# A change to a kernel

A Trainium2 kernel in raw Bass. Each change is traced through the code before it is run; then its result is given, and at the end why.

## The inputs

From the reference program:

~~~python
D_MODEL = 1024
BATCH = 1
SEQ = 1024
DEPTH = 2
NUM_MIXERS = 3
HEAD_DIM = 128
D_INNER = 2 * D_MODEL
MEM_HEADS = 4
MEM_LEN = 256
MIX_HEADS = D_INNER // HEAD_DIM - MEM_HEADS
A_KV_HEADS = MIX_HEADS // 3
A_GROUP = MIX_HEADS // A_KV_HEADS
A_WINDOW = 128
B_GROUPS = ((128, 1), (512, 4), (2048, 16))
NA_ROWS = 8
NA_COLS = 16
GRID_W = 64
ROPE_THETA = 500000.0
ROPE_DIMS = HEAD_DIM // 4
LN_EPS = 1e-5
ALPHA = (2 * DEPTH) ** 0.25
BETA = (8 * DEPTH) ** -0.25
NEG_INF = -1e30
N_A = len(range(0, DEPTH, NUM_MIXERS))
N_B = len(range(1, DEPTH, NUM_MIXERS))
N_C = len(range(2, DEPTH, NUM_MIXERS))
SPLIT_A = (MIX_HEADS * HEAD_DIM, A_KV_HEADS * HEAD_DIM, A_KV_HEADS * HEAD_DIM, MEM_HEADS * HEAD_DIM, D_INNER)
SPLIT_B = (len(B_GROUPS) * MIX_HEADS * HEAD_DIM, MIX_HEADS * HEAD_DIM, MIX_HEADS * HEAD_DIM, MEM_HEADS * HEAD_DIM, D_INNER)
SPLIT_C = (MIX_HEADS * HEAD_DIM, MIX_HEADS * HEAD_DIM, MIX_HEADS * HEAD_DIM, MEM_HEADS * HEAD_DIM, D_INNER)
def setup_inputs(seed: int = 0) -> dict:
    key = jax.random.key(seed)
    ks = jax.random.split(key, 12)
    nrm = jax.random.normal
    f32 = jnp.float32
    x = nrm(ks[0], (BATCH, SEQ, D_MODEL), f32)
    mem = nrm(ks[1], (BATCH, MEM_LEN, D_MODEL), f32)
    w_in_a = nrm(ks[2], (N_A, D_MODEL, sum(SPLIT_A)), f32) * D_MODEL ** -0.5
    sink_a = nrm(ks[3], (N_A, MIX_HEADS), f32)
    w_in_b = nrm(ks[4], (N_B, D_MODEL, sum(SPLIT_B)), f32) * D_MODEL ** -0.5
    w_in_c = nrm(ks[5], (N_C, D_MODEL, sum(SPLIT_C)), f32) * D_MODEL ** -0.5
    rpb_c = nrm(ks[6], (N_C, MIX_HEADS, 2 * NA_ROWS - 1, 2 * NA_COLS - 1), f32) * 0.1
    w_mkv = nrm(ks[7], (DEPTH, D_MODEL, 2 * MEM_HEADS * HEAD_DIM), f32) * D_MODEL ** -0.5
    w_out = nrm(ks[8], (DEPTH, D_INNER, D_MODEL), f32) * (D_INNER ** -0.5 * BETA)
    ln_g = 1.0 + 0.05 * nrm(ks[9], (DEPTH, D_MODEL), f32)
    ln_b = 0.02 * nrm(ks[10], (DEPTH, D_MODEL), f32)
    return {"x": x, "mem": mem, "w_in_a": w_in_a, "sink_a": sink_a, "w_in_b": w_in_b,
            "w_in_c": w_in_c, "rpb_c": rpb_c, "w_mkv": w_mkv, "w_out": w_out,
            "ln_g": ln_g, "ln_b": ln_b}
def setup_inputs(seed=0):
    import zlib
    import numpy as np
    out = dict(_drawn_inputs(seed))
    spreads = {}
    factors = {'mem': 3.847, 'sink_a': 8.0, 'w_mkv': 3.595}
    for name, (base, spread) in spreads.items():
        noise = np.random.default_rng([zlib.crc32(name.encode()), seed]).standard_normal(out[name].shape)
        drawn = base * np.exp(spread * noise) if base else spread * noise
        out[name] = __import__('jax').numpy.asarray(drawn.astype(out[name].dtype))
    for name, factor in factors.items():
        out[name] = (out[name] * factor).astype(out[name].dtype)
    return out
~~~

## The kernel

This version passes the check below. Parts that the changes do not touch are left out, as marked.

~~~python
from contextlib import ExitStack
import numpy as np
import concourse.bass as bass
from concourse import mybir
F32 = mybir.dt.float32
F32R = mybir.dt.float32r
ALU = mybir.AluOpType
ACT = mybir.ActivationFunctionType
P = 128
D = 1024
L = 1024
MEM = 256
DH = 128
HEADS = 12
# ... lines 15 to 27 left out
TILES = L // P
# ... lines 29 to 42 left out
STEPS = 4 * PRODUCTS
PAIRS = (20, 40)
FIRST_PAIR = (0, 20)
# ... lines 46 to 73 left out
def stage_of(g, j):
    layer = layer_of(g)
    return LAYER_STAGE[layer] + PRODUCTS * (g - FIRST_PAIR[layer]) + j
def load_of(g, m):
    layer = layer_of(g)
    return LAYER_LOAD[layer] + 4 * (g - FIRST_PAIR[layer]) + m
def last_stage(load):
    if load < MKV_STAGES:
        return load
    for layer in range(DEPTH):
        if load < OUT_LOAD[layer]:
            g, m = divmod(load - LAYER_LOAD[layer], 4)
            return stage_of(g + FIRST_PAIR[layer], (4, 6, 4, 5)[m])
# ... lines 87 to 91 left out
class Dest:
    def __init__(self, buf, kind, rot=0, order=1):
        self.buf, self.kind, self.rot, self.order = buf, kind, rot, order
        self.rope = kind in ("k", "q")
        self.factor = -SCALE if kind in ("q", "m") else 1.0
    def pieces(self, h):
        first = h * HALF
        if self.order > 1 or first >= self.rot:
            return [(first - self.rot, first, HALF)]
        return [(0, self.rot, HALF - self.rot), (L - self.rot, 0, self.rot)]
    def views(self, h, parts=P):
        buf = self.buf[0:parts, :]
        if self.order > 1:
            d, n = self.order, HALF // self.order
            return [(buf.rearrange("p (r n) -> p r n", r=d)[:, :, h * n:(h + 1) * n],
# ... lines 107 to 109 left out
        return [(buf[:, at:at + n], taker(t - h * HALF, n)) for at, t, n in self.pieces(h)]
class Pair:
    def __init__(self, g, first, second, columns):
        self.g, self.dests, self.columns = g, (first, second), columns
        self.ropes = []
        gates = [e for e in range(2) if self.dests[e].kind == "g"]
# ... lines 116 to 121 left out
class Job:
    def __init__(self, start, tiles, order, values, out, group=0, sink=None, whole=True, stat=0,
                 needs=(), rows=None, gap=2):
        self.gap = gap
        self.start, self.tiles, self.order, self.values, self.out = start, tiles, order, values, out
        self.group, self.sink, self.whole, self.stat = group, sink, whole, stat
        self.needs, self.rows = dict(needs), rows
        self.number = 0
        halves = [t // 4 for t in order]
# ... lines 131 to 137 left out
def encoder(nc, x, mem, w_in_a, sink_a, w_in_b, w_mkv, w_out, ln_g, ln_b,
            rope_cos, rope_sin, mask_a, mask_b, mask_w, mask_b2, identity, out):
    ctx = ExitStack()
    with ctx:
# ... lines 142 to 175 left out
        work = sb("work", [P, WORDS])
# ... lines 177 to 200 left out
        b_q = [at(14336, L), at(0, L), at(1024, L)]
# ... lines 202 to 206 left out
        b_o = [None, at(11264, L), at(12288, L)]
# ... lines 208 to 238 left out
        r5_done = sem("r5_done")
        r2_done = sem("r2_done")
        c12_done = sem("c12_done")
        c22_done = sem("c22_done")
# ... lines 243 to 269 left out
        s_ready = sem("s_ready")
        s_free = sem("s_free")
# ... lines 272 to 330 left out
        for i in range(HEADS):
            add_pair(w_in_b[0], b_col(0, i), Dest(b_q[0], "q", rot=W_B),
                     b_col(1, i), Dest(b_q[1], "q", rot=4 * W_B))
            pairs[-1].ropes = later + [(1, 1, 57), (1, 0, 61)]
            add_pair(w_in_b[0], B_K + i * DH, Dest(b_k, "k", order=4), B_V + i * DH, Dest(b_v, "v"))
            pairs[-1].ropes = soon
            q = Dest(b_q[2], "q", order=16)
# ... lines 338 to 342 left out
        mq_b = [b_vbuf[0], b_q[0], b_q[1], b_k]
        add_pair(w_in_b[0], B_MQ + DH, Dest(mq_b[1], "m"), B_MQ + 2 * DH, Dest(mq_b[2], "m"))
        add_pair(w_in_b[0], B_MQ + 3 * DH, Dest(mq_b[3], "m"), B_G + (HEADS - 1) * DH, gate_b)
        mg_b = [b_q[2], b_k16, b_vbuf[2], b_gate]
# ... lines 347 to 350 left out
        def step_at(layer, pair, s):
            return STEPS * pair + s
        def pair_at(layer, T, offset):
# ... lines 354 to 356 left out
            return pairs[FIRST_PAIR[layer] + n]
# ... lines 358 to 361 left out
        for layer in range(DEPTH):
            for g in range(FIRST_PAIR[layer], FIRST_PAIR[layer] + PAIRS[layer]):
                T0 = step_at(layer, g - FIRST_PAIR[layer], 0)
# ... lines 365 to 374 left out
        def ready(g, e, h):
            if pairs[g].dests[e].rope:
                return rope_done, rope_no[g, e, h] + 1
            return landed(g, e, h)
        def a_tiles(q, k):
            tiles = []
            for t in range(TILES):
                lo, hi = max(t - 1, 0), min(t + 2, TILES)
                m0 = (lo - t + 1) * P
                tiles.append((q[:, t * P:(t + 1) * P], k[:, lo * P:hi * P], (hi - lo) * P,
                              m_a[:, m0:m0 + (hi - lo) * P],
                              [(b, (b - lo) * P) for b in range(lo, hi)]))
            return tiles
        def mem_tiles(q, k, zero):
            return [(q[:, t * P:(t + 1) * P], k, MEM, zero, [(0, 0), (1, P)])
                    for t in range(TILES)]
        def b_tiles(g):
            q, tiles = b_q[g], []
            kd = b_k.rearrange("p (r n) -> p r n", r=4)
            if g == 0:
                for t in range(TILES - 1):
                    tiles.append((q[:, t * P:(t + 1) * P], kd[:, :, 32 * t:32 * t + 64], 2 * P, m_b,
                                  [(t, 0), (t + 1, P)]))
                ends = b_k.rearrange("p (r t n) -> p r t n", r=4, t=TILES)[:, :, 0:TILES:TILES - 1, :]
                tiles.append((q[:, L - P:L], ends, 2 * P, m_w, [(0, 0), (TILES - 1, P)]))
            elif g == 1:
                qd = dilated(q, 4)
                for r in range(4):
                    for e, m in enumerate((m_b, m_w)):
                        tiles.append((qd[:, r, e * P:(e + 1) * P], kd[:, r, :], 2 * P, m,
                                      [(2 * r, 0), (2 * r + 1, P)]))
            else:
                for t in range(TILES):
                    cols = slice(t * P, (t + 1) * P)
                    tiles.append((q[:, cols], b_k16[:, cols], P, m_b2, [(t, 0)]))
            return tiles
        def chunks_of(v):
            return lambda c: v[:, c * P:(c + 1) * P]
        jobs, outcomes, fills = ([], []), ([], []), ({}, {})
        stores, store_done = {name: 0 for name in stored}, {}
        def add_job(layer, pair, s, **kw):
            job = Job(step_at(layer, pair, s), **kw)
            jobs[layer].append(job)
            return job
        def add_outcome(layer, number, o, gate, gate_pair, e, t1, t0, t_store, name, head=None):
            stores[name] += 1
            store_done[layer, number] = stored[name], 16 * stores[name]
            outcomes[layer].append((number, o, gate, gate_pair, e, {1: t1, 0: t0}, t_store, name,
                                    head))
        def free(name):
            return [(stored[name], 16 * stores[name])] if stores[name] else []
        A_ORDER = (5, 6, 7, 4, 3, 2, 1, 0)
        MEM_ORDER = (4, 5, 6, 7, 0, 1, 2, 3)
        for u in range(KV):
            for j in range(GROUP):
                h, gk, gq = u * GROUP + j, 4 * u, 4 * u + 1 + j
                job = add_job(0, 4 * u + 2 + j, 2, tiles=a_tiles(a_q[h % 2], a_k[u % 2]),
                              order=A_ORDER, values=chunks_of(a_vbuf), out=a_o[j], sink=h,
                              stat=h % 3, gap=3,
                              needs={0: [ready(gk, 0, 0), ready(gq, 0, 1)], 4: [ready(gq, 0, 0)]})
                job.free = free(f"o{j}")
                gp = 4 * u + (2, 3, 5)[j] if h < HEADS - 1 else 4 * KV
                T0 = step_at(0, gp, 0)
                add_outcome(0, h, a_o[j], a_gate, gp, 1, T0 + 35, T0 + 36, T0 + 37, f"o{j}")
            first = step_at(0, 4 * u + 2, 0)
            here = [(c22_done, 4 * u + 1), (c21_done, 4 * u + 1)]
            tiles_v = [a_v[:, t * P:(t + 1) * P] for t in range(TILES)]
            fills[0][first] = (here, tiles_v[0:4], a_vbuf, 0)
            fills[0][first + 1] = (here, tiles_v[4:8], a_vbuf, HALF)
        for i, (pair, s) in enumerate(((17, 2), (17, 18), (18, 6), (19, 2))):
            gq = (1, 16, 17, 18)[i]
            e = 1 if i == 0 else 0
            kv, name = a_kv[i % 2], f"o{i % 3}"
            job = add_job(0, pair, s, tiles=mem_tiles(mq_a[i], kv[:, 0:MEM], m_0), order=MEM_ORDER,
                          values=chunks_of(kv[:, MEM:2 * MEM]), out=a_o[i % 3], stat=3,
                          needs={0: [ready(gq, e, 1), (mem_kv_in[i], 16)], 4: [ready(gq, e, 0)]})
            job.free = free(name)
            T0 = step_at(0, (17, 18, 19, 19)[i], 0)
            t1, t0 = (T0 + 31, T0 + 32) if i != 2 else (T0 + 26, T0 + 28)
            add_outcome(0, HEADS + i, a_o[i % 3], a_k[0] if i == 2 else a_gate,
                        (17, 18, 19, 19)[i], 0 if i == 2 else 1, t1, t0, max(t0, t1) + 1, name)
        stores_after = [dict(stores)]
        F = FIRST_PAIR[1]
        for i in range(HEADS):
            pa, pb, pc = F + 3 * i, F + 3 * i + 1, F + 3 * i + 2
            parity = i % 2
            name = "o0" if parity == 0 else "o3"
            after = [(mixed, 10 * i)] if i else []
            job = add_job(1, 3 * i + 2, 2, tiles=b_tiles(0), order=(4, 5, 6, 3, 2, 1, 0, 7),
                          values=chunks_of(b_vbuf[0]), out=b_o0[parity], group=0, whole=False,
# ... lines 465 to 473 stand in the diff
                          values=chunks_of(b_vbuf[2]), rows=(rows_16_in, 32 * (i + 1)),
                          out=b_o[2], group=2, whole=False, stat=2,
                          gap=3 if i < HEADS - 1 else 2,
                          needs={0: [ready(pc, 0, 0), (k16_done, i + 1)]})
            job.free = after
            T0 = step_at(1, 3 * i + 5, 0)
            gp = (F + 3 * i + 5, 1) if i < HEADS - 1 else (F + 37, 1)
            add_outcome(1, i, b_o0[parity], b_gate, gp[0], gp[1], T0 + 44, T0 + 34, T0 + 45, name, i)
            T0 = step_at(1, 3 * i + 2, 0)
            tiles_v = [b_v[:, t * P:(t + 1) * P] for t in range(TILES)]
            fills[1][T0 + 3] = ([(c22_done, pb + 1)], tiles_v[4:8], b_vbuf[0], HALF)
            fills[1][T0 + 4] = ([(c21_done, pb + 1)], tiles_v[0:4], b_vbuf[0], 0)
        kv_b = [b_v[:, 0:HALF], b_vbuf[1][:, 0:HALF], b_vbuf[1][:, HALF:], turned]
        o_b = [(b_o0[0], "o0"), (b_vbuf[0], "vb0"), (b_q[0], "q0"), (b_o0[0], "o0")]
        for i, (pair, s) in enumerate(((37, 18), (38, 6), (38, 22), (39, 10))):
            gq, e = ((None, 0), (F + 36, 0), (F + 36, 1), (F + 37, 0))[i]
            kv, (o, name) = kv_b[i], o_b[i]
            needs = {0: [(mem_kv_in[i], 32)]}
            if i == 0:
                needs[0].append((mq_in, 16))
            else:
                needs[0].append(ready(gq, e, 1))
                needs[4] = [ready(gq, e, 0)]
            job = add_job(1, pair, s, tiles=mem_tiles(mq_b[i], kv[:, 0:MEM], m_b), order=MEM_ORDER,
                          values=chunks_of(kv[:, MEM:2 * MEM]), out=o, stat=3, needs=needs)
            job.free = free(name)
            T0 = step_at(1, (38, 38, 39, 39)[i], 0)
            t1, t0 = ((T0 + 28, T0 + 29), (T0 + 32, T0 + 36), (T0 + 28, T0 + 29),
                      (T0 + 33, T0 + 35))[i]
            add_outcome(1, HEADS + i, o, mg_b[i], F + (38, 38, 39, 39)[i], (0, 1, 0, 1)[i], t1, t0,
                        t0 + 1, name)
        stores_after.append(dict(stores))
        tile_no, x_no, y_no, job_no = {}, {}, {}, 0
        def stat_time(i):
            return step_at(1, 3 * i + 4, 27 if i < HEADS - 1 else 22)
        stats_at = {stat_time(i): i for i in range(HEADS)}
        y_at = ({}, {})
        for layer in range(DEPTH):
            for number, o, gate, gp, e, times, t_store, name, head in outcomes[layer]:
                for h in range(2):
                    assert times[h] not in y_at[layer]
                    y_at[layer][times[h]] = (number, h)
        x_total = 0
        def tile_at(layer, T, lag):
            for job in jobs[layer]:
                n, odd = divmod(T - lag - job.start, job.gap)
                if not odd and 0 <= n < TILES:
                    return job, n
            return None
        for layer in range(DEPTH):
            for job in jobs[layer]:
                job.number, job_no = job_no, job_no + 1
            for T in steps(layer):
                if T in fills[layer]:
                    x_no[layer, T, "fill"], x_total = x_total, x_total + 1
                due = tile_at(layer, T, LAG_T)
                if due is not None:
                    x_no[layer, T, "tile"], x_total = x_total, x_total + 1
                if layer == 1 and T in stats_at:
                    x_no[layer, T, "stat"], x_total = x_total, x_total + 1
                if T in y_at[layer]:
                    y_no[(layer,) + y_at[layer][T]] = len(y_no)
        def tile_count(job, n):
            return job.number * TILES + n
        def norm_count(job, n):
            earlier = 3 * HEADS if job.number > HEADS + MEM_HEADS else 0
            return tile_count(job, n) - earlier * TILES
        def soft_rows_of(i):
            return (r5 if i < HEADS - 1 else turned)[0:3 * TILES, 0:2 * P].rearrange(
                "p (a n) -> p a n", a=2)
        def turned_views(dest, h):
            b = turned[0:ROPE, :]
            if dest.order > 1:
                return [(b.rearrange("p (r n) -> p r n", r=dest.order), dest.views(h, ROPE)[0][1])]
            return [(take(b), take) for _, take in dest.views(h, ROPE)]
        def y_ready(layer, number):
            return max(y_no[layer, number, h] for h in range(2)) + 1
        def x_of_tile(layer, job, n):
            return x_no[layer, job.start + job.gap * n + LAG_T, "tile"]
        def products(layer):
            return STEPS * PAIRS[layer]
        def s_view(layer, b, n, sink=False):
# ... lines 556 to 558 left out
        def p_view(layer, b, n, sink=False):
# ... lines 560 to 563 left out
        def source(n):
            for layer in range(DEPTH):
                j = n - LAYER_STAGE[layer]
                if 0 <= j < PRODUCTS * PAIRS[layer]:
                    g, j = FIRST_PAIR[layer] + j // PRODUCTS, j % PRODUCTS
# ... lines 569 to 582 left out
        def pair_product(n):
            for layer in range(DEPTH):
                j = n - LAYER_STAGE[layer]
                if 0 <= j < PRODUCTS * PAIRS[layer]:
                    return FIRST_PAIR[layer] + j // PRODUCTS, j % PRODUCTS
# ... lines 588 to 647 left out
        def is_late(n):
            piece = out_piece(n)
            return piece is not None and piece[2] in LATE
# ... lines 651 to 673 left out
        def _(sp):
# ... lines 675 to 681 left out
            def weight_piece(load):
# ... lines 683 to 686 left out
                for layer in range(DEPTH):
                    if load < OUT_LOAD[layer]:
                        n, m = divmod(load - LAYER_LOAD[layer], 4)
                        w, c0, c1 = pairs[FIRST_PAIR[layer] + n].columns
# ... lines 691 to 734 left out
            def memory_a(T):
# ... lines 736 to 740 left out
                for i, when in ((0, step_at(0, 17, 26)), (1, step_at(0, 18, 14))):
                    if T == when:
                        sp.wait_ge(pv_done, tile_count(jobs[0][HEADS + i], TILES - 1) + 1)
# ... lines 744 to 761 left out
            def values(T):
                for i in range(HEADS):
# ... lines 764 to 771 left out
                    if T == step_at(1, 3 * i + 2, 14):
                        sp.wait_ge(values_out, 16 * (i + 1))
                        if i > 0:
                            sp.wait_ge(pv_done, tile_count(jobs[1][3 * i - 1], TILES - 1) + 1)
# ... lines 776 to 783 left out
            def exchange(T):
                for i in range(HEADS):
                    s = T - step_at(1, 3 * i + 5, 0)
                    if s == 0:
                        stat = x_no[1, stat_time(i), "stat"]
                        sp.wait_ge(t_free, stat + 1)
# ... lines 790 to 804 left out
                    if s == 18:
# ... lines 806 to 808 left out
                        else:
                            sp.wait_ge(pv_done, tile_count(jobs[1][3 * HEADS], TILES - 1) + 1)
# ... lines 811 to 817 left out
            def memory_b(T):
                if T == step_at(1, 3, 2):
                    sp.wait_ge(c22_done, FIRST_PAIR[1] + 3)
                    sp.wait_ge(c21_done, FIRST_PAIR[1] + 3)
                    nc.sync.dma_start(mq_dram, b_gate).then_inc(spilled, 16)
                if T == step_at(1, 37, 4):
                    sp.wait_ge(pv_done, tile_count(jobs[1][3 * HEADS - 3], TILES - 1) + 1)
# ... lines 825 to 830 left out
                if T == step_at(1, 37, 2):
                    sp.wait_ge(pv_done, tile_count(jobs[1][3 * HEADS - 2], TILES - 1) + 1)
# ... lines 833 to 836 left out
            def run(layer):
                for T in steps(layer):
# ... lines 839 to 845 left out
                    if T == products(layer) - 11:
                        sp.wait_ge(*product_done(FIRST_PAIR[layer] + PAIRS[layer] - 1, 1))
# ... lines 848 to 909 left out
        def _(pool):
# ... lines 911 to 913 left out
            def run(layer):
                for T in steps(layer):
                    if layer == 1:
                        if T == step_at(1, 37, 0):
                            pool.wait_ge(s_free, tile_count(jobs[1][3 * HEADS - 2], TILES - 1) + 1)
# ... lines 919 to 930 left out
        def _(pe):
# ... lines 932 to 960 left out
            def product_begins(g, j):
                layer = layer_of(g)
                first = g == FIRST_PAIR[layer]
# ... lines 964 to 995 left out
            def scores(layer, job, n):
                q, k, size, _, _ = job.tiles[job.order[n]]
                for s, value in job.needs.get(n, ()):
                    pe.wait_ge(s, value)
                count = tile_count(job, n)
                if count >= 2:
                    pe.wait_ge(s_free, count - 1)
                nc.tensor.matmul(SB[count % 2][:, 0:size], q, k, start=True, stop=True
                                 ).then_inc(s_ready, 1)
            def transposes(layer, job, n):
                x_n, count = x_of_tile(layer, job, n), tile_count(job, n)
                size, chunks = job.tiles[job.order[n]][2], job.tiles[job.order[n]][4]
                p = p_view(layer, count % 3, size)
                if job.whole:
# ... lines 1010 to 1018 left out
            def outputs(layer, job, n):
                t, count = job.order[n], tile_count(job, n)
                if n == 0 and job.number > 0:
                    pe.wait_ge(o_free, 2 * job.number)
                if n == 0 and job.rows is not None:
# ... lines 1024 to 1026 left out
                chunks = job.tiles[t][4]
# ... lines 1028 to 1031 left out
            def statistics(T):
                x_n = x_no[1, T, "stat"]
                pe.wait_ge(exp_done, tile_count(jobs[1][3 * stats_at[T] + 2], TILES - 1) + 1)
# ... lines 1035 to 1040 left out
            def run(layer):
                for T in steps(layer):
                    if T < products(layer):
                        g, s = FIRST_PAIR[layer] + T // STEPS, T % STEPS
# ... lines 1045 to 1060 left out
                    if due is not None:
                        outputs(layer, *due)
                    due = tile_at(layer, T, LAG_T)
                    if due is not None:
# ... lines 1065 to 1068 left out
                    if due is not None:
# ... lines 1070 to 1097 left out
            def out_projection(layer):
                g = FIRST_PAIR[layer] + PAIRS[layer] - 1
                tiles = 8 * (jobs[layer][-1].number + 1)
                transposed = max(n for key, n in x_no.items() if key[0] == layer) + 1
                freed = {0: (c21_done, c11_done)[(g + 0) % 2], 1: (c21_done, c11_done)[(g + 1) % 2]}
                copied_out = [(s_free, tiles), (s_free, tiles), (freed[0], g + 1),
                              (t_free, transposed), (t_free, transposed),
                              (o_free, 2 * (jobs[layer][-1].number + 1)),
                              (o_free, 2 * (jobs[layer][-1].number + 1)), (freed[1], g + 1)]
# ... lines 1107 to 1159 left out
        def _(act):
            def split_hi(n):
# ... lines 1162 to 1164 left out
                if before is not None:
# ... lines 1166 to 1209 left out
            def first_part(g, h, j, done):
                dest = pairs[g].dests[0]
# ... lines 1212 to 1214 left out
                if h == 0 and g == FIRST_PAIR[1]:
# ... lines 1216 to 1221 left out
            def fifth_part(layer, g):
                if g > FIRST_PAIR[layer]:
# ... lines 1224 to 1227 left out
                exchanged = sum(1 for i in range(HEADS - 1) if FIRST_PAIR[1] + 3 * i + 5 <= g)
# ... lines 1229 to 1231 left out
                evicted(r5, PB[1 - g % 2][:, :], pairs[g].dests[1].factor).then_inc(r5_done, 1)
            def last_part(g):
                dest = pairs[g].dests[1]
                if g == FIRST_PAIR[1]:
# ... lines 1236 to 1245 left out
            def transposed(layer, job, n):
                x_n, count = x_of_tile(layer, job, n), tile_count(job, n)
                cols = len(job.tiles[job.order[n]][4]) * P
# ... lines 1249 to 1251 left out
            def statistics(T):
                i, x_n = stats_at[T], x_no[1, T, "stat"]
                if i < HEADS - 1:
                    act.wait_ge(c22_done, FIRST_PAIR[1] + 3 * i + 5)
# ... lines 1256 to 1260 left out
            def exponential(layer, job, n):
                t, count = job.order[n], tile_count(job, n)
                size, sink = job.tiles[t][2], job.sink is not None
                act.wait_ge(s_free, count + 1)
                nc.scalar.activation(p_view(layer, count % 3, size, sink),
                                     s_view(layer, count % 3, size, sink), ACT.Exp,
                                     bias=low[:, job.stat, t:t + 1], scale=-1.0,
                                     accum_out=zsum[:, job.stat, t:t + 1]).then_inc(exp_done, 1)
            def placed(job, h):
                b, o = OB[job.bank(h)], job.out
                if job.whole:
                    return [(b[:, :], o[:, h * HALF:(h + 1) * HALF])]
                if job.group == 2:
                    return [(b[:, :].rearrange("p (r n) -> p r n", r=TILES),
                             dilated(o, 16)[:, h * TILES:(h + 1) * TILES, :])]
                if job.group == 1:
# ... lines 1277 to 1284 left out
            def output_half(job, n):
# ... lines 1286 to 1288 left out
                act.wait_ge(pv_done, tile_count(job, n) + 1)
# ... lines 1290 to 1292 left out
            def keys_in_runs(i):
                act.wait_ge(*ready(FIRST_PAIR[1] + 3 * i + 1, 0, 0))
# ... lines 1295 to 1297 left out
            def squashed(key):
# ... lines 1299 to 1303 left out
                nc.scalar.activation(r5, pairs[g].dests[e].buf[:, h * HALF:(h + 1) * HALF], ACT.Tanh,
# ... lines 1305 to 1308 left out
            def y_tile(layer, q):
                slot, (h, e) = q % Y_RAW, Y_ORDER[q]
                act.wait_ge(y_full[slot], 16 * ((layer * 2 * NE + q) // Y_RAW + 1))
                if q == 0:
                    act.wait_ge(*product_done(FIRST_PAIR[layer] + PAIRS[layer] - 1, 2))
# ... lines 1314 to 1320 left out
            def run(layer):
                for T in steps(layer):
                    pair = pair_at(layer, T, 4)
                    if pair is not None:
                        first_part(pair.g, 0, 0, r1_done)
                    pair = pair_at(layer, T, 8)
                    if pair is not None:
                        fifth_part(layer, pair.g)
                    pair = pair_at(layer, T, 12)
                    if pair is not None:
                        first_part(pair.g, 1, 2, r2_done)
                    pair = pair_at(layer, T, STEPS)
                    if pair is not None:
                        last_part(pair.g)
# ... lines 1335 to 1338 left out
                    if due is not None:
# ... lines 1340 to 1343 left out
                    if due is not None:
# ... lines 1345 to 1348 left out
                    if due is not None and due[1] in due[0].done:
# ... lines 1350 to 1408 left out
        def _(dve):
# ... lines 1410 to 1412 left out
            def split_lo(n):
# ... lines 1414 to 1418 left out
                if due is not None and due[1] == 0 and due[0] in FIRST_PAIR:
                    first_sum(due[0])
                if due is not None and due[1] == 1:
# ... lines 1422 to 1498 left out
            def summed(g, e, h, j, bank_, before, done):
                dest = pairs[g].dests[e]
# ... lines 1501 to 1508 left out
            def turn(key):
                g, e, h = key
                dest = pairs[g].dests[e]
# ... lines 1512 to 1517 left out
            def by_cosine(key):
                g, e, h = key
                dve.wait_ge(rope_turned, rope_no[key] + 1)
                for view, take in pairs[g].dests[e].views(h, ROPE):
                    two(view, view, take(cosb[:, h * HALF:(h + 1) * HALF]), ALU.mult)
            def by_sine(key):
                g, e, h = key
                for b, take in turned_views(pairs[g].dests[e], h):
                    mul = two(b, b, take(sinb[:, h * HALF:(h + 1) * HALF]), ALU.mult)
                mul.then_inc(rope_mul, 1)
            def turn_ends(key):
                g, e, h = key
                dest = pairs[g].dests[e]
# ... lines 1531 to 1534 left out
            def gated(key):
                g, e, h = key
                half = pairs[g].dests[e].buf[:, h * HALF:(h + 1) * HALF]
# ... lines 1538 to 1545 left out
            def mask(layer, job, n):
                t, count = job.order[n], tile_count(job, n)
                size, m = job.tiles[t][2:4]
                dve.wait_ge(s_ready, count + 1)
                if layer == 1 and job.whole:
                    dve.wait_ge(zeroed, 1)
                start = 3.0e38 if job.sink is None else sinks_neg[:, job.sink:job.sink + 1]
                s, raw_s = s_view(layer, count % 3, size), SB[count % 2][:, 0:size]
                if layer == 1 and job.group == 0 and not job.whole:
                    raw_s = raw_s.rearrange("p (r n) -> p n r", r=4)
                    s, m = (v.rearrange("p (n r) -> p n r", r=4) for v in (s, m))
                nc.vector.tensor_tensor_reduce(s, raw_s, m, 1.0, start, ALU.add, ALU.min,
                                               low[:, job.stat, t:t + 1]).then_inc(s_free, 1)
            def normalise(layer, job, n):
                t, count, m = job.order[n], tile_count(job, n), norm_count(job, n)
                dve.wait_ge(exp_done, count + 1)
                nc.vector.reciprocal(zinv[:, job.stat, t:t + 1], zsum[:, job.stat, t:t + 1]
                                     ).then_inc(zinv_done, 1)
                p = p_view(layer, count % 3, job.tiles[t][2])
                dve.wait_ge(zinv_done, m + 1)
                nc.vector.tensor_scalar(p, p, zinv[:, job.stat, t:t + 1], None, ALU.mult
                                        ).then_inc(p_done, 1)
            m_tok, z_tok = soft_tok[:, 0], soft_tok[:, 1]
            def for_groups(v):
                return v.unsqueeze(1).broadcast_to([BLOCKS, 3, L // BLOCKS])
            def weights_begin(i):
                n = 11 * i
                dve.wait_ge(soft_back, 96 * (i + 1))
                if i > 0:
                    dve.wait_ge(weight_out, 16 * i)
                for g, d in enumerate(DIL):
                    nc.vector.tensor_copy(
                        soft_tok[:, :, g, :].rearrange("b a (m r) -> b a m r", r=d),
                        soft_in[:, :, g, :].rearrange("b a (r m) -> b a m r", r=d)
                    ).then_inc(comb, 1)
                dve.wait_ge(comb, n + 3)
                nc.vector.tensor_tensor(w_sum, m_tok[:, 0, :], m_tok[:, 1, :], ALU.min
                                        ).then_inc(comb, 1)
                dve.wait_ge(comb, n + 4)
                nc.vector.tensor_tensor(w_sum, w_sum, m_tok[:, 2, :], ALU.min).then_inc(comb, 1)
                dve.wait_ge(comb, n + 5)
                nc.vector.tensor_tensor(weight, for_groups(w_sum), m_tok, ALU.subtract
                                        ).then_inc(comb, 1)
            def weights_end(i):
                n = 11 * i
                dve.wait_ge(comb_exp, i + 1)
                nc.vector.tensor_tensor(z_tok, weight, z_tok, ALU.mult).then_inc(comb, 1)
                dve.wait_ge(comb, n + 7)
                nc.vector.tensor_tensor(w_sum, z_tok[:, 0, :], z_tok[:, 1, :], ALU.add
                                        ).then_inc(comb, 1)
                dve.wait_ge(comb, n + 8)
                nc.vector.tensor_tensor(w_sum, w_sum, z_tok[:, 2, :], ALU.add).then_inc(comb, 1)
                dve.wait_ge(comb, n + 9)
                nc.vector.reciprocal(w_sum, w_sum).then_inc(comb, 1)
                dve.wait_ge(comb, n + 10)
                nc.vector.scalar_tensor_tensor(out=weight, in0=weight, scalar=0.5,
                                               in1=for_groups(w_sum), op0=ALU.mult, op1=ALU.mult
                                               ).then_inc(comb, 1)
            def mix(i, h, part):
                cols, n = slice(h * HALF, (h + 1) * HALF), 10 * i + 5 * h
                o = [o[:, cols] for o in (b_o0[i % 2], b_o[1], b_o[2])]
                if part < 3:
                    if part == 0:
                        dve.wait_ge(weight_in, 16 * (2 * i + h + 1))
                        dve.wait_ge(o_free, 2 * jobs[1][3 * i + 2].number + 2)
                    two(o[part], o[part], wT[:, part, :], ALU.mult).then_inc(mixed, 1)
                elif part == 3:
                    dve.wait_ge(mixed, n + 2)
                    two(o[0], o[0], o[1], ALU.add).then_inc(mixed, 1)
                else:
                    dve.wait_ge(mixed, n + 4)
                    two(o[0], o[0], o[2], ALU.add).then_inc(mixed, 1)
            def output(layer, T):
                number, h = y_at[layer][T]
                _, o, gate, g, e, _, _, _, head = outcomes[layer][number]
                cols = slice(h * HALF, (h + 1) * HALF)
                dve.wait_ge(gate_done, gate_no[g, e, h] + 1)
                if head is not None:
                    dve.wait_ge(mixed, 10 * head + 5 * h + 5)
                    two(o[:, cols], o[:, cols], gate[:, cols], ALU.mult).then_inc(y_done, 1)
                    return
                job = jobs[layer][number if layer == 0 else number + 2 * HEADS]
                dve.wait_ge(o_free, 2 * job.number + 2)
                nc.vector.scalar_tensor_tensor(out=o[:, cols], in0=o[:, cols], scalar=0.5,
                                               in1=gate[:, cols], op0=ALU.mult, op1=ALU.mult
                                               ).then_inc(y_done, 1)
            def y_tile(layer, q):
                slot = y_slot(Y_ORDER[q][1])
                dve.wait_ge(y_hi, layer * 2 * NE + q + 1)
                two(y_split[:, slot, 1, :], y_raw[:, q % Y_RAW, :], y_split[:, slot, 0, :].bitcast(F32),
                    ALU.subtract).then_inc(y_lo, 1)
            def run(layer):
                for T in steps(layer):
                    pair = pair_at(layer, T, 16)
                    if pair is not None:
                        summed(pair.g, 0, 1, 3, PB[1 - pair.g % 2], r2_done, c12_done)
                    pair = pair_at(layer, T, 20)
                    if pair is not None:
                        if pair.g == FIRST_PAIR[1]:
# ... lines 1645 to 1650 stand in the diff
                        summed(pair.g, 0, 0, 5, PB[1 - pair.g % 2], r1_done, c11_done)
                    first_pair(layer, T)
                    pair = pair_at(layer, T, 23)
                    if pair is not None and pair.g + 1 < FIRST_PAIR[layer] + PAIRS[layer]:
                        fourth_sum(pair.g + 1)
                    for when, weight_sum in ((3, first_sum), (15, third_sum)):
                        pair = pair_at(layer, T, when)
                        if pair is not None and pair.g + 1 < FIRST_PAIR[layer] + PAIRS[layer]:
                            weight_sum(pair.g + 1)
                    for job in jobs[layer]:
                        if job.sink is not None and job.start == T:
                            sink_columns(job)
                    due = tile_at(layer, T, LAG_MASK)
                    if due is not None:
                        mask(layer, *due)
                    due = tile_at(layer, T, LAG_NORM)
                    if due is not None and due[0].whole:
                        normalise(layer, *due)
                    if T < products(layer) and T % 4 == 2:
                        split_lo(LAYER_STAGE[layer] + T // 4 + AHEAD)
                    for part, rotary in enumerate((turn, by_cosine, by_sine, turn_ends)):
                        if T - part in ropes_at[layer]:
                            rotary(ropes_at[layer][T - part])
                    if layer == 1:
                        for i in range(HEADS):
                            s = T - step_at(1, 3 * i + 5, 0)
                            if s == 11:
                                weights_begin(i)
                            if s == 14:
                                weights_end(i)
                            for h, times in ((0, (25, 27, 28, 29, 30)), (1, (39, 40, 41, 42, 43))):
                                if s in times:
                                    mix(i, h, times.index(s))
                    if T in gates_at[layer]:
                        gated(gates_at[layer][T])
                    if T in y_at[layer]:
                        output(layer, T)
                    if T == products(layer) - 2:
                        y_tile(layer, 0)
            def memory_projection():
                for i in range(4):
                    memory_lo(i)
                for n in range(AHEAD):
                    split_lo(n)
                for n in range(MKV_STAGES):
                    split_lo(n + AHEAD)
                    if 4 <= n < 20 and n % 4:
                        (first_token_sum, second_token_sum, fourth_token_sum)[n % 4 - 1](
                            0, (n - 4) // 4)
                    for j, i in x_during(n):
                        x_low(0, j, i)
                third_sum(0)
                fourth_sum(0)
                dve.wait_ge(consts, 2)
                dve.wait_ge(const_in, 16 * 5)
                nc.vector.tensor_scalar(sinks_neg[:, :], sinks[:, :], -1.0, None, ALU.mult
                                        ).then_inc(sink_done, 1)
                dve.wait_ge(sink_done, 1)
            def out_projection(layer):
                def stage(m):
                    if OUT_STAGE[layer] + m < STAGES:
                        split_lo(OUT_STAGE[layer] + m)
                    for q in y_events(m) if m < OUT_STAGES else ():
                        y_tile(layer, q)
                def add(h, b):
                    t, cols = 4 * h + b // 2, slice((b % 2) * HALF, (b % 2 + 1) * HALF)
                    if b % 2 == 0:
                        dve.wait_ge(res_in[t], 16 * (layer + 1))
                    dve.wait_ge(br_ready, layer * 16 + h * 8 + b + 1)
                    nc.vector.scalar_tensor_tensor(out=rows[:, t, cols], in0=rows[:, t, cols],
                                                   scalar=ALPHA, in1=BB[b][:, :],
                                                   op0=ALU.mult, op1=ALU.add).then_inc(z_free, 1)
                def half_statistics(t, k):
                    dve.wait_ge(z_free, 2 * (layer * TILES + t) + k + 1)
                    nc.vector.bn_stats(stats[:, t, k, :], rows[:, t, k * HALF:(k + 1) * HALF]
                                       ).then_inc(ln_stat, 1)
                def moments(t):
                    n = layer * TILES + t
                    dve.wait_ge(ln_stat, 2 * n + 2)
                    nc.vector.bn_aggr(mv[:, t, :], stats[:, t, :, :].rearrange("p a b -> p (a b)")
# ... lines 1731 to 1766 left out
                if layer == 0:
                    third_sum(FIRST_PAIR[1])
                    fourth_sum(FIRST_PAIR[1])
# ... lines 1770 to 1822 left out
~~~

## The check

Each version is built for the chip and then run in the instruction-level simulator with its race detector on. The run must end, and the outputs must be finite and agree with the reference within bounds. A version can fail by a data race, a semaphore race, a deadlock, NaN or inf, wrong values, a read of memory that it has not written, or a refusal by the build. The simulator fills memory that was never written with NaN and refuses most reads of bytes that still belong to an earlier tile.

## Change 1, to the kernel above

~~~diff
--- before.py
+++ after.py
@@ -465,9 +465,9 @@
                           stat=0, gap=3, needs={0: [ready(pa, 0, 0), ready(pb, 0, 1)],
                                          3: [ready(pb, 0, 0)]})
             job.free = free(name)
-            job = add_job(1, 3 * i + 3, 2, tiles=b_tiles(1), order=tuple(range(TILES)),
+            job = add_job(1, 3 * i + 2, 26, tiles=b_tiles(1), order=tuple(range(TILES)),
                           values=chunks_of(b_vbuf[1]), rows=(rows_4_in, 32 * (i + 1)),
-                          out=b_o[1], group=1, whole=False, stat=1,
+                          out=b_o[1], group=1, whole=False, stat=1, gap=3,
                           needs={0: [ready(pa, 1, 0), ready(pb, 0, 0)]})
             job.free = after
             job = add_job(1, 3 * i + 4, 2, tiles=b_tiles(2), order=tuple(range(TILES)),
@@ -1645,6 +1645,9 @@
                             dve.wait_ge(rows_out, 16 * TILES)
                         if pair.g == FIRST_PAIR[1] + 5:
                             dve.wait_ge(spilled, 16)
+                        if layer == 1 and pair.dests[1].buf is b_q[1] and pair.g > FIRST_PAIR[1]:
+                            i = (pair.g - FIRST_PAIR[1]) // 3 - 1
+                            dve.wait_ge(s_ready, tile_count(jobs[1][3 * i + 1], TILES - 1) + 1)
                         summed(pair.g, 1, 1, 4, PB[pair.g % 2], r5_done, c22_done)
                     pair = pair_at(layer, T, 24)
                     if pair is not None:
~~~

### Trace

1. Inventory.
   - Hunk 1: the group-1 job of head i moves from `step_at(1, 3 * i + 3, 2)` to `step_at(1, 3 * i + 2, 26)`, and its gap goes from 2 to 3. It touches the issue steps of its scores, masks, exponentials, transposes, outputs and evictions, with b_q[1], b_k, b_vbuf[1], b_o[1] and stat 1.
   - Hunk 2: DVE gains an `s_ready` wait before the half-1 sum that writes b_q[1].

2. Step length. PRODUCTS is in omitted lines. The memory jobs at (37,18), (38,6), (38,22), (39,10) carry eight tiles of gap 2, and `stage_of` uses product 6. Seven products and STEPS = 28 fit both. Taking pair 3i+2 as origin, group 0 scores at 2, 5, ..., 23. Group 1 was at 30..44 and is now at 26, 29, ..., 47. Group 2 starts at 58 and the next head at 86. Does `tile_at`, which returns only one job, lose a tile? All three ranges stay disjoint at any common lag, so no tile is lost.

3. Are inputs ready four steps earlier? `ready(pa, 1, 0)` follows the rope at 61 from pa, which is step 5 here. `ready(pb, 0, 0)` was already needed by group 0 at n = 3, step 11. PE still waits on both at n = 0. The values still wait for `rows_4_in` at 32 * (i + 1). The load lines are omitted, but the printed SP waits at step 14 need only this head's `values_out` and the previous head's group 2, so they do not depend on the new job.

4. Who overwrites b_q[1]? Pair F+3i+3 starts at 28. Its half-1 sum is on DVE at 28+20 = 48, and `last_part` on ACT is at 56. The old last score at 44 preceded product 4 (44..47). The new one at 47 shares a step with that product's end, so product completion alone might not cover it. The new wait does: g-F = 3 gives i = 0 and jobs[1][1]; g-F = 18 gives i = 5 and jobs[1][16]; g-F = 36 gives i = 11 and jobs[1][34]. That last pair writes `mq_b[2]`, which is the same object as b_q[1], so `is` holds. The value is `tile_count(..., TILES - 1) + 1`, attained when the eighth score matmul completes. The first pair is rightly excluded.

5. Is the half-0 write at 56 ordered? Product 6 is issued at 52..55, after the score at 47. The Trainium skill says matmuls complete in program order, so a product-6 completion covers the score. The exact wait in `last_part` is omitted; the DVE wait also precedes it in the schedule.

6. Can the new DVE wait hang? At step 48 it needs score n = 7 on PE at step 47. That score needs `s_free` of n = 5, whose score was at 41. LAG_MASK is omitted; a lag of a few steps puts that mask before 48. The mask of n = 7 follows the new wait, and nothing printed makes score 7 wait for it. No cycle is visible.

7. b_o[1]: head i-1's mix reads it at steps 25..30 and 39..43 here. Group 1's eviction has `job.free = after`, i.e. `mixed` >= 10*i, reached at step 43. The first half finishes at n = 3: old score step 36, new 35. Does ACT now block DVE before 43? The (18,6) job bounds the eviction lag at about 8: last score 20, consumer at 28. ACT may therefore reach the wait one step sooner than before. The mix parts at 39..43 wait only on `weight_in`, an earlier `o_free` and their own `mixed`. Other DVE work through 43 would have to need a later ACT instruction. The group-1 masks need PE scores only, and `normalise` is skipped for non-whole jobs. The remaining DVE waits are partly omitted, so a small deadlock risk stays.

8. Output banks: outputs n = 0 waits `o_free` at 2 * job.number, covering group 0's evictions. Three steps separate group 0's last tile from group 1's first; memory jobs pass with two.

9. P slots and transposes: `x_no` is recomputed from `job.start + job.gap * n`, and fills (3, 4) and the statistics at -1 precede group 1's transposes. `low[:, 1]` is rewritten by masks after PE's earlier statistics, which precede the scores in PE order.

10. Tail: head 11's scores end at pair 36 step 19. Pool's `s_free` wait at (37,0) and SP's `pv_done` wait at (37,2) name job 34 and still follow it. b_k's next writes come from the pair starting at 56, after 47.

11. Weighing. The riskiest new access is score n = 7 against the half-1 sum into b_q[1]; `dve.wait_ge(s_ready, ...)` closes it. The residual risk is a stall cycle through `mixed` in step 7, which no printed line completes. A pass is forecast.

Verdict before the run: it passes the check (chance of passing: 80 in 100).

### Result

The version passed the check.

## Why change 1 passed

A near version failed with a data race:

~~~text
RaceCondition: Single-core race (core 0)
WRITE(work) without proper synchronization with prior op READ(work) which is PE instruction #4210, but this WRITE is only synchronized with PE instructions through #4209.
Prior Instruction I-7017 :  PE Matmult wait:S[s_free]>=142 out=[dt.float32@bank3_set:[[512, 128], [1, 256]]] in=[dt.float32@work_set+2816:[[17152, 128], [1, 256]], dt.float32@work_set+515:[[17152, 128], [4, 128]]] start_tensor_calc=True stop_tensor_calc=True tile_size=(128, 128) tile_position=(0, 0)  update:S[s_ready]++1
[cut]
~~~

From that version to this one:

~~~diff
--- before.py
+++ after.py
@@ -1646,4 +1646,7 @@
                         if pair.g == FIRST_PAIR[1] + 5:
                             dve.wait_ge(spilled, 16)
+                        if layer == 1 and pair.dests[1].buf is b_q[1] and pair.g > FIRST_PAIR[1]:
+                            i = (pair.g - FIRST_PAIR[1]) // 3 - 1
+                            dve.wait_ge(s_ready, tile_count(jobs[1][3 * i + 1], TILES - 1) + 1)
                         summed(pair.g, 1, 1, 4, PB[pair.g % 2], r5_done, c22_done)
                     pair = pair_at(layer, T, 24)
~~~

The schedule move puts head 0's group-1 scores at 26, 29, ..., 47, counted from pair 3i+2. The next pair's half-1 sum into `b_q[1]` is at 28+20 = 48, and its product 4 occupies 44..47. The last score therefore shares product 4's last step, and waiting for that product need not cover the score.

The near version shows this. Its prior read waits `s_free>=142`, so `count` is 143 = 17·8+7. Sixteen layer-0 jobs precede, so this is `jobs[1][1]`, tile 7. The operand at `work_set+515`, step 4, is `qd[:, 3, 128:256]` of `b_q[1] = at(0, L)`: 3+4·128 = 515. The WRITE is synchronized only through PE #4209, one instruction short of #4210. The message does not name the writer; likely it is the DVE `summed(pair.g, 1, 1, 4, ...)`.

The added `dve.wait_ge(s_ready, tile_count(jobs[1][3 * i + 1], TILES - 1) + 1)` asks for 144, which that matmul's own `then_inc(s_ready, 1)` supplies. The rule, from the message, is that a write must be synchronized with the reading engine's instructions through the prior read. Before the move the last score was at 44, three steps before product 4's last step; likely the product's completion covered it. The order within a step is left out. The pass settles nothing about the chip.

The trace in hindsight. The forecast was right. Step 4 decided it; step 6 found no cycle, and the completed run settles its doubt and step 7's deadlock doubt for this case.

Step 4: "preceded product 4 (44..47)" is false: 44 is that product's first step.

Step 7: "bounds the eviction lag at about 8: last score 20, consumer at 28" is false. The (18,6) job's outcome uses pair 19, so its consumers are at 54 and 56 from pair 18, a bound of 34 steps. The tightest printed memory job is (39,10): last score 24, first consumer 33, so 9. The one-step shift, 36 to 35, stands. The same step says that the mix reads `b_o[1]` at 25..30 and 39..43; by `mix`, only parts 1 and 3 touch it, at 27, 29, 40 and 42, and part 1 also writes it.

Step 10: "head 11's scores end at pair 36 step 19" holds for its group 1 only; its group 2 scores in pair 37, at 2 to 16.

The step length, mask lag, eviction waits and `last_part` wait rested on left-out lines.

To carry over. When a job is rescheduled later or stretched, compare its last operand read with the next overwrite of that buffer, and check that the writer waits on a count which that last read, or a later instruction that completes after it, increments.
